# A change to a kernel

A Trainium2 kernel in Tile. Each change is traced through the code before it is run; then its result is given, and at the end why.

## The inputs

From the reference program:

~~~python
D_MODEL = 1024
BATCH = 1
SEQ = 256
DEPTH = 2
D_FF = 2816
NORM_EPS = 1e-6
NSA_HEADS = 8
NSA_KV_HEADS = 2
NSA_GROUP = NSA_HEADS // NSA_KV_HEADS
NSA_HEAD_DIM = 64
CMP_BLOCK = 32
CMP_STRIDE = 16
SEL_BLOCK = 64
SEL_TOPK = 16
WINDOW = 512
Q_BLOCK = 128
ROPE_THETA = 10000.0
FORCE_SCORE = 1e4
SSD_HEADS = 16
SSD_HEAD_DIM = 64
SSD_D_INNER = SSD_HEADS * SSD_HEAD_DIM
SSD_GROUPS = 2
SSD_STATE = 128
SSD_CONV = 4
SSD_CHUNK = 128
SSD_NORM_EPS = 1e-5
RWKV_HEAD_DIM = 64
RWKV_HEADS = D_MODEL // RWKV_HEAD_DIM
DECAY_LORA = 64
AAA_LORA = 64
GATE_LORA = 160
RWKV_GN_EPS = 64e-5
N_EVEN = (DEPTH + 1) // 2
N_ODD = DEPTH // 2
NSA_Q_W = NSA_HEADS * NSA_HEAD_DIM
NSA_KV_W = NSA_KV_HEADS * NSA_HEAD_DIM
SSD_XBC = SSD_D_INNER + 2 * SSD_GROUPS * SSD_STATE
IN_SPLITS = (NSA_Q_W, NSA_KV_W, NSA_KV_W, NSA_KV_W, NSA_KV_W, NSA_KV_W, NSA_KV_W,
             NSA_HEADS * 3, SSD_D_INNER, SSD_XBC, SSD_HEADS)
IN_WIDTH = sum(IN_SPLITS)
MIX_OUT_WIDTH = NSA_Q_W + SSD_D_INNER
def setup_inputs(seed=0):
    out = dict(first_inputs(seed))
    for name, value in second_inputs(seed + 1).items():
        if name != "x":
            out[name + "_2"] = value
    return out
def setup_inputs(seed=0):
    import zlib
    import numpy as np
    out = dict(_drawn_inputs(seed))
    spreads = {}
    factors = {'a_cmp_pe_k': 8.0,
     'a_cmp_pe_v': 8.0,
     'c_w1': 8.0,
     'c_w2': 8.0,
     'c_ln_b': 3.984,
     'norm_g_2': 6.185,
     'lam_q2_2': 8.0,
     'subln_g_2': 8.0,
     'final_g_2': 2.672}
    for name, (base, spread) in spreads.items():
        noise = np.random.default_rng([zlib.crc32(name.encode()), seed]).standard_normal(out[name].shape)
        drawn = base * np.exp(spread * noise) if base else spread * noise
        out[name] = __import__('jax').numpy.asarray(drawn.astype(out[name].dtype))
    for name, factor in factors.items():
        out[name] = (out[name] * factor).astype(out[name].dtype)
    return out
~~~

## The kernel

This version passes the check below. Parts that the changes do not touch are left out, as marked.

~~~python
import itertools
import math
from contextlib import ExitStack
import numpy as np
import concourse.bass as bass
import concourse.tile as tile
from concourse import mybir
F32 = mybir.dt.float32
FR = mybir.dt.float32r
BF = mybir.dt.bfloat16
I32 = mybir.dt.int32
AF = mybir.ActivationFunctionType
OP = mybir.AluOpType
AX = mybir.AxisListType.X
PSUM = bass.MemoryType.PSUM
T = 256
D = 1024
TM = T + 16
F = 2816
KT = D // 128
FT = F // 128
EPS = 1e-6
def _tables():
# ... lines 24 to 55 left out
    c["hcos"] = np.tile(np.cos(ang2), (4, 1))
# ... lines 57 to 61 left out
CTAB = _tables()
PACKS = {
# ... lines 64 to 68 left out
def consts():
    return {f"c_{p}": np.ascontiguousarray(np.concatenate([CTAB[k] for k in ks], 1)) for p, ks in PACKS.items()}
SHARED = {"qr0", "qr1", "kr0", "kr1", "ropeA", "ropeB", "P", "PT", "R", "E", "yt", "xds", "xd", "state", "ecs", "sq", "zs", "vbd", "yh", "yl"}
UW, NRAW, NHL = 1024, 3, 4
# ... lines 73 to 76 left out
class Net:
    def __init__(self, ctx, tc, a):
# ... lines 79 to 81 left out
        self.const = ctx.enter_context(tc.tile_pool(name="const", bufs=1))
        self.io = ctx.enter_context(tc.tile_pool(name="io", bufs=1))
        self.wp = ctx.enter_context(tc.tile_pool(name="wp", bufs=1))
        self.sm = ctx.enter_context(tc.tile_pool(name="sm", bufs=4))
        self.ps = ctx.enter_context(tc.tile_pool(name="ps", bufs=1, space=PSUM))
        self.n = 0
        self.x = [self.io.tile([128, D], F32, name=f"x{t}") for t in range(2)]
# ... lines 89 to 92 left out
    def load_pack(self, p, pool):
        w = sum(CTAB[k].shape[1] for k in PACKS[p])
        t = pool.tile([128, w], F32, name=self.nm("cp"), tag=f"cp{p}")
        self.nc.sync.dma_start(t, self.a[f"c_{p}"])
        o = 0
        for k in PACKS[p]:
            self.ctab[k] = t[:, o:o + CTAB[k].shape[1]]
            o += CTAB[k].shape[1]
    def c(self, name):
        return self.ctab[name]
    def phase(self, pool, nraw=0, nhl=0, tmp=None):
        self.pool, self.nloc, self.unit = pool, (nraw, nhl), 0
        self.tmp, self.local = tmp, None
        self.background, self.rate = [], 0
    def t512(self, name):
        tag, bufs = self.tmp
        return self.pool.tile([128, 512], F32, name=self.nm(name), tag=tag, bufs=bufs)
    def slot(self, tag, dt, common, local):
        if not local or self.unit % (common + local) < common:
            return self.wp.tile([128, UW], dt, name=self.nm(tag), tag=tag, bufs=common)
        if self.local:
            pool, tag, bufs = self.local
            return pool.tile([128, UW], dt, name=self.nm(tag), tag=tag, bufs=bufs)
        return self.pool.tile([128, UW], dt, name=self.nm(tag), tag="x" + tag, bufs=local)
    def tick(self, n):
        while n and self.background:
            try:
                next(self.background[0])
                n -= 1
            except StopIteration:
                self.background.pop(0)
    def drain(self):
        self.tick(1 << 20)
    def nm(self, s):
        self.n += 1
        return f"{s}_{self.n}"
    def psum_p(self):
        return self.psum("pj", 2)
    def psum(self, tag="at", bufs=4):
        return self.ps.tile([128, 512], F32, name=self.nm(tag), tag=tag, bufs=bufs)
    def tr_psum(self):
        return self.psum("tr", 2)
    def small(self, n, tag, dt=F32, bufs=4):
        return self.sm.tile([128, n], dt, name=self.nm(tag), tag=tag, bufs=bufs)
    def weight(self, src, kt, cols, srcs=None, gain=None):
        nc = self.nc
        raw = self.slot("raw", F32, NRAW, self.nloc[0])
        r = raw[:, : kt * cols].rearrange("p (k c) -> p k c", k=kt)
        for dst, s in srcs(r) if srcs else [(r, src)]:
            nc.sync.dma_start(dst, s)
        out = self.split(r, kt, cols, gain)
        self.tick(self.rate)
        return out
# ... lines 146 to 159 left out
    def mm3(self, out, xh, xl, wh, wl, start, stop, w_stationary=False):
        mm = self.nc.tensor.matmul
        if w_stationary:
            mm(out, wh, xh, start=start, stop=False)
            mm(out, wh, xl, start=False, stop=False)
            mm(out, wl, xh, start=False, stop=stop)
        else:
            mm(out, xh, wh, start=start, stop=False)
            mm(out, xh, wl, start=False, stop=False)
            mm(out, xl, wh, start=False, stop=stop)
    def rsqrt_steps(self, y, i, w, p, v, scalar=False):
        V_ = self.nc.vector
        def yyv():
            if scalar:
                V_.scalar_tensor_tensor(w, y, v, y, op0=OP.mult, op1=OP.mult)
            else:
                V_.tensor_tensor(w, y, y, OP.mult)
                V_.tensor_tensor(w, w, v, OP.mult)
        V_.tensor_single_scalar(i, v.bitcast(I32), 1, op=OP.logical_shift_right)
# ... lines 179 to 185 left out
        V_.scalar_tensor_tensor(y, p, 1.875, y, op0=OP.add, op1=OP.mult)
        return y
    def rsqrt(self, v, n, tag="rs"):
        i = self.small(n, tag + "i", I32, 2)
        y, w, p = (self.small(n, tag + c, F32, 2) for c in "ywp")
        return self.rsqrt_steps(y, i, w, p, v, n == 1)
    def rstd_of(self, src, n, eps, tag):
        nc = self.nc
        v = self.small(1, tag + "v", F32, 2)
        if n == 2:
            nc.vector.scalar_tensor_tensor(v, src[:, 0:1], eps, src[:, 1:2], op0=OP.add, op1=OP.add)
        else:
            nc.vector.tensor_scalar(v, src, eps, None, op0=OP.add)
        return self.rsqrt(v, 1, tag)
    def load_const(self):
        nc, a = self.nc, self.a
        for t in range(2):
            nc.sync.dma_start(self.x[t], a["x"][0, t * 128:(t + 1) * 128, :])
        gn = self.const.tile([120, 128], F32, name="gn")
        nc.sync.dma_start(gn[0:96], a["norm_gains"].rearrange("l i (k p) -> (l i k) p", p=128))
        nc.sync.dma_start(gn[96:112], a["norm_g_2"].rearrange("l (k p) -> (l k) p", p=128))
        nc.sync.dma_start(gn[112:120], a["subln_g_2"].rearrange("l (k p) -> (l k) p", p=128))
        p = self.tr_psum()
        nc.tensor.transpose(p[:, :120], gn, self.ident[:120, :120])
        self.gT = self.const.tile([128, 120], F32, name="gT")
        nc.vector.tensor_copy(self.gT, p[:, :120])
    def gain(self, layer, i, k):
        c = (layer * 6 + i) * 8 + k
        return self.gT[:, c:c + 1]
    def rstd_x(self, t):
        nc = self.nc
        ss = self.small(2, f"fss{t}", F32, 2)
        for j in range(2):
            junk = self.io.tile([128, 512], BF, name=self.nm("junk"), tag="junk", bufs=1)
            nc.scalar.activation(junk, self.x[t][:, j * 512:(j + 1) * 512], AF.Square, scale=D ** -0.5, accum_out=ss[:, j:j + 1])
        return self.rstd_of(ss, 2, EPS, f"frs{t}")
# ... lines 222 to 238 left out
    def xT(self, t, layer, i, norm=False):
        nc = self.nc
        if t == 0:
            self.xh = self.io.tile([128, KT, 272], FR, name=self.nm("xh"), tag="xh", bufs=1)
            self.xl = self.io.tile([128, KT, 272], FR, name=self.nm("xl"), tag="xl", bufs=1)
        c = slice(t * 128, (t + 1) * 128)
        def evac(k, p):
            g = self.gain(layer, i, k)
            nc.scalar.activation(self.xh[:, k, c], p, AF.Copy, scale=g)
            nc.vector.scalar_tensor_tensor(self.xl[:, k, c], p, g, self.xh[:, k, c], op0=OP.mult, op1=OP.subtract)
        self.transposed(t, self.rstd_x(t) if norm else None, evac)
    def residual(self, t, banks, layer, i, c):
        nc = self.nc
        ss = self.small(2, "rss", F32, 2)
        hg = [self.t512("hg") for _ in range(2)]
        for j in range(2):
            junk = self.io.tile([128, 512], BF, name=self.nm("junk"), tag="junk", bufs=1)
            nc.scalar.activation(junk, banks[j], AF.Square, scale=D ** -0.5, accum_out=ss[:, j:j + 1])
            nc.vector.scalar_tensor_tensor(hg[j], banks[j], c, self.gb[j], op0=OP.mult, op1=OP.mult)
        r = self.rstd_of(ss, 2, EPS, "res")
        for j in range(2):
            s = slice(j * 512, (j + 1) * 512)
            nc.vector.scalar_tensor_tensor(self.x[t][:, s], hg[j], r, self.x[t][:, s], op0=OP.mult, op1=OP.add)
    def load_gain(self, layer, i):
        self.gb = [self.t512("gb") for _ in range(2)]
        for j in range(2):
            self.nc.sync.dma_start(self.gb[j], self.a["norm_gains"][layer, i, j * 512:(j + 1) * 512].partition_broadcast(128))
    def ffn_pre(self, layer, which):
        gi = 0 if which == 1 else 4
        def pre(t):
            self.xT(t, layer, gi)
            if t == 0:
                self.rstd = [None, None]
            self.rstd[t] = self.rstd_x(t)
        return pre
    def ffn(self, layer, which, nxt):
# ... lines 275 to 279 left out
        with tc.tile_pool(name=self.nm("ffn"), bufs=1) as fp:
# ... lines 281 to 283 left out
            for c in range(6):
                w = 512 if c < 5 else 256
                nt = w // 128
                hth.append(fp.tile([128, nt, T], FR, name=self.nm("hth"), tag=f"hth{c}"))
                htl.append(fp.tile([128, nt, T], FR, name=self.nm("htl"), tag=f"htl{c}"))
# ... lines 289 to 293 left out
                def load(i, u):
                    units[i, u] = self.weight((wg, wu)[i][:, u * kq:(u + 1) * kq, cs], kq, w)
                def run(i, t, k):
                    h, l = units[i, k // kq]
                    tk = slice(t * 128, (t + 1) * 128)
                    self.mm3((gp, up)[i][t][:, :w], self.xh[:, k, tk], self.xl[:, k, tk], h[:, k % kq, :], l[:, k % kq, :], k == 0, k == KT - 1)
# ... lines 300 to 313 left out
                for t in range(2):
                    s = fp.tile([128, 512], F32, name=self.nm("s"), tag="s", bufs=2)
# ... lines 316 to 326 left out
    def chmajor(self, xi, w, nct, evac, n=T):
        for b in range(nct // 2):
            units = [self.weight(w[:, u * 4:(u + 1) * 4, b * 256:(b + 1) * 256], 4, 256) for u in range(2)]
            bank = self.psum_p()
            for q in range(2):
                for k in range(KT):
                    h, l = xi(k)
                    wh, wl = units[k // 4]
                    cs = slice(q * 128, (q + 1) * 128)
                    self.mm3(bank[:, q * 256:(q + 1) * 256], h, l, wh[:, k % 4, cs], wl[:, k % 4, cs], k == 0, k == KT - 1, True)
            evac(b * 2, bank.rearrange("p (q c) -> p q c", q=2))
# ... lines 338 to 354 left out
        def run(k, t, j):
            h, l = units[k]
            tk = slice(t * 128, (t + 1) * 128)
            js = slice(j * 512, (j + 1) * 512)
            xh, xl = xi(k)
            self.mm3(banks[t][j], xh[:, tk], xl[:, tk], h[:, 0, js], l[:, 0, js], k == 0, k == nk - 1)
# ... lines 361 to 394 left out
    def rope_tok(self, pool, out, src, t, off, dims):
# ... lines 396 to 399 left out
        def b(x, extra):
            for _ in range(extra):
                x = x[:, None]
            return x
        tot = int(np.prod(dims))
        A = pool.tile([128, 512], F32, name=self.nm("ropeA"), tag="t2k", bufs=N2K)
        B = pool.tile([128, 512], F32, name=self.nm("ropeB"), tag="t2k", bufs=N2K)
# ... lines 407 to 421 left out
    def m0_pre(self, t):
        self.xT(t, 0, 2, norm=True)
    def mixer0(self, nxt):
# ... lines 425 to 427 left out
        mp = self.ctx2.enter_context(tc.tile_pool(name=self.nm("m0"), bufs=1))
        self.phase(mp, 1, 2, ("t2k", N2K))
        self.load_pack("a", mp)
        def tile_(shape, tag, dt=F32, bufs=1):
            if tag in SHARED:
                tag, bufs = "t2k", N2K
            return mp.tile(shape, dt, name=self.nm(tag), tag=tag, bufs=bufs)
# ... lines 435 to 464 left out
        kbd = tile_([128, 2, 2, T], "kbd")
        nc.gpsimd.memset(kbd, 0.0)
        V = tile_([128, 2, 2, 128], "V")
        gates = tile_([128, 2, 24], "gates")
# ... lines 469 to 509 left out
        def evac_x(ct, bv):
            cb = tile_([128, 2, 259], "cb", bufs=2)
            nc.gpsimd.memset(cb[:, :, 0:3], 0.0)
            nc.scalar.copy(cb[:, :, 3:259], bv)
            for q in range(2):
                c = ct + q
                nc.scalar.activation(xc[:, c, :], bv[:, q, :], AF.Identity, scale=cw[:, 36 + c:37 + c], bias=cbias[:, c:c + 1])
                for i in range(3):
                    nc.vector.scalar_tensor_tensor(xc[:, c, :], cb[:, q, i:i + 256], cw[:, i * 12 + c:i * 12 + c + 1], xc[:, c, :], op0=OP.mult, op1=OP.add)
        oTh = tile_([128, 4, T], "oTh", FR)
        oTl = tile_([128, 4, T], "oTl", FR)
        S = {}
        def attention():
            prep = self.ssd_decays(mp, dtr, pb[:, 1, :], S)
            for _ in self.nsa(mp, kcb, vbd, qT, kbd, V, gates, oTh, oTl, S):
                next(prep, None)
                yield
            yield from prep
        self.background, self.rate = [attention()], 2
        self.chmajor(xi, win[:, :, 2328:3864], 12, evac_x)
# ... lines 530 to 539 left out
        def evac_z(ct, bv):
            nc.scalar.activation(zs[ct // 2], bv, AF.Silu, bias=zero)
# ... lines 542 to 545 left out
        ones = tile_([128, 128], "ones")
        nc.gpsimd.memset(ones, 1.0)
        yh, yl = [], []
        def gated(t):
# ... lines 550 to 582 left out
        def wrows(k, r):
            if k < 4:
                return [(r[v * 64:(v + 1) * 64], wa[v, :, k:k + 1, :]) for v in range(2)]
            return [(r, wb[:, k - 4:k - 3, :])]
        def xo(k, t):
            if k < 4:
                return oTh[:, k, t * 128:(t + 1) * 128], oTl[:, k, t * 128:(t + 1) * 128]
            i = t * 2 + (k - 4) // 4
            return yh[i][:, k % 4, :], yl[i][:, k % 4, :]
# ... lines 592 to 598 left out
    def keys(self, p, kbd, i, t):
        for v in range(2):
            r = slice(v * 64, (v + 1) * 64)
            self.nc.scalar.copy(kbd[r, i, v, t * 128:(t + 1) * 128], p[r, 128 * (i + 1):128 * (i + 2)])
    def compress(self, mp, lhs, w2):
        nc, a = self.nc, self.a
        mm = nc.tensor.matmul
        def tile_(shape, tag, dt=F32, bufs=1):
            return mp.tile(shape, dt, name=self.nm(tag), tag=tag, bufs=bufs)
        kcb = tile_([128, 32], "kcb")
        nc.gpsimd.memset(kcb, 0.0)
        vbd = tile_([128, 8, 64], "vbd")
        for i, n in enumerate("kv"):
            w1 = self.wp.tile([128, 16, 64], F32, name=self.nm("w1"), tag="raw", bufs=NRAW)
# ... lines 613 to 634 left out
    def nsa(self, mp, kcb, vbd, qT, kbd, V, gates, oTh, oTl, S):
        nc, a, tc = self.nc, self.a, self.tc
        mm = nc.tensor.matmul
        def tile_(shape, tag, dt=F32, bufs=1):
            if tag in SHARED:
                tag, bufs = "t2k", N2K
            return mp.tile(shape, dt, name=self.nm(tag), tag=tag, bufs=bufs)
# ... lines 642 to 652 left out
        for t in range(2):
# ... lines 654 to 671 left out
            pcT.append(pc)
            yield
        for t in range(2):
            nk = t + 1
            tk = slice(t * 128, (t + 1) * 128)
            oT = self.psum()
            for br in range(2):
                P = []
                mx = self.small(8, "mx")
                sm = self.small(8, "sm")
                W = nk * 128
                hpb = 512 // W
                for u in range(8 // hpb):
# ... lines 685 to 707 left out
                    S["last"] = pt[:, hpb - 1, 0:1]
                    yield
                for kb in range(nk):
                    PT = []
# ... lines 712 to 721 left out
                    for v in range(2):
                        mm(oT[v * 64:(v + 1) * 64, :], V[:, kb, br, v * 64:(v + 1) * 64], PT[v], start=br == 0 and kb == 0, stop=False)
                    yield
            for j in range(4):
                mm(oT[:, j * 128:(j + 1) * 128], vbd[:, 2 * j:2 * j + 2, :].rearrange("p v d -> p (v d)"), pcT[t], start=False, stop=j == 3)
            ov = oT.rearrange("p (j c) -> p j c", j=4)
            nc.scalar.activation(oTh[:, :, tk], ov, AF.Copy)
            nc.vector.tensor_tensor(oTl[:, :, tk], ov, oTh[:, :, tk], OP.subtract)
            yield
    def softplus(self, x, n, sgn=1.0):
        nc = self.nc
# ... lines 733 to 750 left out
    def ssd_decays(self, mp, dtr, a_log, S):
        nc = self.nc
        mm = nc.tensor.matmul
        def tile_(shape, tag, dt=F32, bufs=1):
            if tag in SHARED:
                tag, bufs = "t2k", N2K
            return mp.tile(shape, dt, name=self.nm(tag), tag=tag, bufs=bufs)
# ... lines 758 to 765 left out
        S["ds"] = tile_([128, 16], "ds")
        yield
        for c in range(2):
            for q in range(4):
                h0 = q * 4
                R = tile_([128, 4, 128], "R", bufs=2)
# ... lines 772 to 776 left out
                if c == 0:
                    nc.vector.tensor_copy(S["ds"][:, h0:h0 + 4], E[:, :, 127])
                yield
        for g in range(2):
            S["ecs", g] = ecs = tile_([128, 4, 128], "ecs")
# ... lines 782 to 787 left out
            nc.scalar.activation(ecs, bank.rearrange("p (i l) -> p i l", i=4), AF.Exp)
            yield
    def ssd(self, mp, xc, dsk, S, c):
        nc = self.nc
        mm = nc.tensor.matmul
        def tile_(shape, tag, dt=F32, bufs=1):
            if tag in SHARED:
                tag, bufs = "t2k", N2K
            return mp.tile(shape, dt, name=self.nm(tag), tag=tag, bufs=bufs)
# ... lines 797 to 804 left out
        for g in range(2):
# ... lines 806 to 809 left out
            nc.vector.tensor_tensor(xd[g], p.rearrange("p (h e) -> p h e", h=8), S["dt"][:, c, g * 8:(g + 1) * 8, None].to_broadcast([128, 8, 64]), OP.mult)
            yield
        if c == 0:
            Bt = tile_([128, 2, 128], "Bt")
# ... lines 814 to 817 left out
        for g in range(2):
            yd = self.psum()
            for q in range(2):
                E = S["E", c, g * 2 + q]
                nc.vector.tensor_tensor(E, E, cbm[:, g:g + 1, :].to_broadcast([128, 4, 128]), OP.mult)
                for i in range(4):
                    h = q * 4 + i
                    mm(yd[(h % 2) * 64:(h % 2) * 64 + 64, (h // 2) * 128:(h // 2 + 1) * 128], xd[g][:, h, :], E[:, i, :], start=True, stop=True)
            yield
            if c == 1:
                yo = self.psum()
# ... lines 829 to 836 left out
            if c == 1:
                nc.vector.tensor_tensor(xc[:, g * 4:(g + 1) * 4, tk], xc[:, g * 4:(g + 1) * 4, tk], yt, OP.add)
            yield
            if c == 0:
                xs = tile_([128, 8, 64], "xds")
# ... lines 842 to 845 left out
                nc.scalar.copy(S["state", g], bank.rearrange("p (h e) -> p h e", h=8))
                yield
    def dbg(self, name, t):
        pass
    def m1_pre(self, t):
        nc = self.nc
        if t == 0:
            self.hp1 = self.io.tile([128, KT, 257], F32, name=self.nm("hp"), tag="xh", bufs=1)
            nc.gpsimd.memset(self.hp1[:, :, 0:1], 0.0)
        def evac(k, p):
            nc.scalar.activation(self.hp1[:, k, 1 + t * 128:129 + t * 128], p, AF.Copy, scale=self.gain(1, 2, k))
        self.transposed(t, self.rstd_x(t), evac)
    def mixer1(self, nxt):
        nc, a, tc = self.nc, self.a, self.tc
        mm = nc.tensor.matmul
        V_, S_ = nc.vector, nc.scalar
        KAP = float(np.exp(-0.5))
        mp = self.ctx2.enter_context(tc.tile_pool(name=self.nm("m1"), bufs=1))
        dp = self.ctx2.enter_context(tc.tile_pool(name=self.nm("m1d"), bufs=1, space=bass.MemoryType.DRAM))
        self.phase(mp, 0, 0, ("r2k", NR2))
        def tile_(shape, tag, dt=F32, bufs=1):
            return mp.tile(shape, dt, name=self.nm(tag), tag=tag, bufs=bufs)
        def s4(shape, name, dt=F32):
            return mp.tile(shape, dt, name=self.nm(name), tag="t4k", bufs=N4K)
        def s2(shape, name, dt=F32):
            return mp.tile(shape, dt, name=self.nm(name), tag="r2k", bufs=NR2)
        def s8(shape, name):
            return mp.tile(shape, F32, name=self.nm(name), tag="t8k", bufs=2)
        wv = lambda n: a[n][0].rearrange("(k p) c -> p k c", p=128)
        prow = s2([96, 128], "prow")
        nc.sync.dma_start(prow[0:48], a["c_mu"][0].rearrange("i (k p) -> (i k) p", p=128))
        for i, n in enumerate(("c_a0", "c_k_k", "c_k_a", "c_ln_g", "c_ln_b")):
            nc.sync.dma_start(prow[48 + 8 * i:56 + 8 * i], a[n][0].rearrange("(k p) -> k p", p=128))
# ... lines 879 to 885 left out
        a0, k_k, k_a, ln_g, ln_b, r_k, ka1 = (par[:, 48 + 8 * i:56 + 8 * i] for i in range(7))
        w2 = s4([65, D], "w2")
        nc.sync.dma_start(w2[0:64], a["c_w2"][0])
        nc.sync.dma_start(w2[64:65], a["c_w0"])
        a2 = s4([128, D], "a2")
        nc.sync.dma_start(a2[64:128], a["c_a2"][0])
        self.load_pack("b", mp)
# ... lines 893 to 899 left out
        xx = self.io.tile([128, KT, T], F32, name=self.nm("xx"), tag="xl", bufs=1)
        lraw = self.wp.tile([128, KT, 128], F32, name=self.nm("lraw"), tag="raw", bufs=NRAW)
# ... lines 902 to 904 left out
        lmu = self.wp.tile([128, KT, 128], F32, name=self.nm("lmu"), tag="raw", bufs=NRAW)
# ... lines 906 to 909 left out
        for i in range(2):
            for q in range(2):
                ks = slice(q * 4, q * 4 + 4)
                src = hp[:, ks, 1:257]
                if i == 1:
                    src = xx[:, ks, :]
                    V_.tensor_tensor(src, hp[:, ks, 0:256], hp[:, ks, 1:257], OP.subtract)
                hi, lo = s4([128, 4, T], "sh", FR), s4([128, 4, T], "sl", FR)
                S_.activation(hi, src, AF.Copy)
                V_.tensor_tensor(lo, src, hi, OP.subtract)
# ... lines 920 to 922 left out
        ua = tile_([128, T], "ua")
        nc.gpsimd.memset(uT[64:65, :], 1.0)
        S_.activation(uT[0:64, :], bank[0:64, 0:T], AF.Tanh)
        S_.copy(ua[64:128, :], bank[64:128, 0:T])
        def mix(i):
            out = []
            def steps():
                for q in range(2):
                    hi, lo = s4([128, 4, T], "mh", FR), s4([128, 4, T], "ml", FR)
                    out.append((hi, lo))
                    for c in range(2):
                        f = s2([128, 2, T], "mf")
                        for k in range(2):
                            kk = q * 4 + c * 2 + k
                            V_.scalar_tensor_tensor(f[:, k, :], xx[:, kk, :], mu[:, i * 8 + kk:i * 8 + kk + 1], hp[:, kk, 1:257], op0=OP.mult, op1=OP.add)
                        cs = slice(c * 2, c * 2 + 2)
                        S_.activation(hi[:, cs], f, AF.Copy)
                        V_.tensor_tensor(lo[:, cs], f, hi[:, cs], OP.subtract)
                        yield
            return (lambda k: (out[k // 4][0][:, k % 4, :], out[k // 4][1][:, k % 4, :])), steps()
        def run(gen):
            for _ in gen:
                pass
# ... lines 946 to 948 left out
        for t in range(2):
            s = s4([128, D], "sg")
            for j in range(2):
                bank = self.psum()
                mm(bank, uT[0:65, t * 128:(t + 1) * 128], w2[:, j * 512:(j + 1) * 512], start=True, stop=True)
                S_.activation(s[:, j * 512:(j + 1) * 512], bank, AF.Sigmoid)
            sg.append(s)
        at = [s4([128, 4, T], "at") for _ in range(2)]
        km = [s4([128, 4, T], "km") for _ in range(2)]
        E1 = [s4([128, 4, 2, 129], "E1") for _ in range(2)]
        xr, gr = mix(0)
        def rates():
            for hb in range(4):
# ... lines 962 to 965 left out
                for q in range(2):
                    ct = hb * 2 + q
                    S_.activation(at[ct // 4][:, ct % 4, :], bank[:, q * 256:(q + 1) * 256], AF.Sigmoid, bias=a0[:, ct:ct + 1])
                    S_.activation(km[ct // 4][:, ct % 4, :], at[ct // 4][:, ct % 4, :], AF.Identity, scale=k_a[:, ct:ct + 1], bias=ka1[:, ct:ct + 1])
                yield
            for hf in range(2):
                Em = s4([128, 4, 2, 128], "Em")
                for c in range(4):
                    ct = hf * 4 + c
# ... lines 975 to 979 left out
                    S_.activation(Em[:, c], bv[:, :, 1:129], AF.Exp, scale=KAP)
                    yield
                e = Em.rearrange("p c t l -> p c (t l)")
                V_.tensor_tensor(at[hf], at[hf], e, OP.mult)
                V_.tensor_tensor(km[hf], km[hf], e, OP.mult)
                yield
            yield from gr
        kt = [s4([128, 4, T], "kt") for _ in range(2)]
        ssb = self.psum()
        def evac_k(ct, bv):
            S_.copy(kt[ct // 4][:, ct % 4:ct % 4 + 2, :], bv)
            sq = s2([128, 2, T], "sq")
            for q in range(2):
                S_.activation(sq[:, q, :], bv[:, q, :], AF.Square, scale=k_k[:, ct + q:ct + q + 1])
                for t in range(2):
                    c = t * 16 + (ct + q) * 2
                    mm(ssb[:, c:c + 2], sq[:, q, t * 128:(t + 1) * 128], hsel, start=True, stop=True)
# ... lines 997 to 999 left out
        def selection():
            x = s2([8, 512], "sel")
            V_.tensor_copy(x.rearrange("p (h e) -> p h e", h=8), self.ident[0:8, 0:8, None].to_broadcast([8, 8, 64]))
            return x
# ... lines 1004 to 1012 left out
        rnT = s2([8, 2, T], "rnT")
        S_.copy(rnT, p[:8].rearrange("p (f t) -> p f t", f=2))
        At = [s4([128, 4, T], "At") for _ in range(2)]
        def padded(src):
            out = []
            for pr in range(2):
                rs = slice(pr * 64, pr * 64 + 64)
                out.append(s4([128, 4, T], "pad"))
                nc.gpsimd.memset(out[pr][64 - pr * 64:128 - pr * 64], 0.0)
                S_.copy(out[pr][rs], src[rs])
            return out
        nB, kp = [], []
        ND = s8([128, 32, 64], "ND")
        N12b = s4([128, 16, 64], "N12")
        sD = dp.tile([4, 32, 32, 32], F32, name=self.nm("sD"), tag="sD")
        sX = dp.tile([4, 32, 32, 32], F32, name=self.nm("sX"), tag="sX")
        sT = dp.tile([4, 32, 32, 32], F32, name=self.nm("sT"), tag="sT")
        for hf in range(2):
            for c in range(0, 4, 2):
                p = self.tr_psum()
                for q in range(2):
                    ct = hf * 4 + c + q
                    mm(p[:, q * 256:(q + 1) * 256], sel[:, (c + q) * 128:(c + q + 1) * 128], rnT[:, hf], start=True, stop=True)
                for q in range(2):
                    ct = hf * 4 + c + q
                    V_.scalar_tensor_tensor(At[hf][:, c + q, :], kt[hf][:, c + q, :], k_k[:, ct:ct + 1], p[:, q * 256:(q + 1) * 256], op0=OP.mult, op1=OP.mult)
            V_.scalar_tensor_tensor(at[hf], At[hf], -1.0, at[hf], op0=OP.mult, op1=OP.mult)
            nB.append(padded(at[hf]))
            for t in range(2):
                kk1 = At[hf][:, :, t * 128:(t + 1) * 128]
                V_.tensor_tensor(kk1, kk1, E1[hf][:, :, t, 0:128], OP.mult)
            for t in range(2):
                tk = slice(t * 128, (t + 1) * 128)
                for pr in range(2):
                    bank = self.psum()
                    for c in range(4):
                        mm(bank[:, c * 128:(c + 1) * 128], nB[hf][pr][:, c, tk], At[hf][:, c, tk], start=True, stop=True)
                    bv = bank.rearrange("p (c t) -> p c t", c=4)
                    u0 = hf * 8 + pr * 4
                    for b in range(2):
                        bs = slice(b * 64, b * 64 + 64)
                        S_.copy(ND[bs, t * 16 + u0:t * 16 + u0 + 4, :], bv[bs, :, bs])
                    S_.copy(N12b[t * 64:t * 64 + 64, u0:u0 + 4, :], bv[0:64, :, 64:128])
        for b in range(4):
            bs = slice(b * 32, b * 32 + 32)
            nc.gpsimd.dma_start(sD[b].rearrange("u s t -> s u t"), ND[bs, :, (b % 2) * 32:(b % 2) * 32 + 32])
        for hf in range(2):
            V_.tensor_tensor(kt[hf], kt[hf], km[hf], OP.mult)
        LX = s8([128, 2, 32, 32], "LX")
        EL, XE = LX[:, 0], LX[:, 1]
        nc.gpsimd.memset(XE, 0.0)
        nc.gpsimd.memset(XE.rearrange("p s t -> p (s t)")[:, 0:1024:33], 1.0)
        tmp = tile_([128, 256], "etmp")
        def inverses():
            nc.gpsimd.dma_start(EL, sD.rearrange("b u s t -> (b u) s t"))
            for t in range(31, 0, -1):
                w = 32 - t
                tv = tmp[:, 0:t * w].rearrange("p (s w) -> p s w", s=t)
                V_.tensor_tensor(tv, EL[:, 0:t, t:t + 1].to_broadcast([128, t, w]), XE[:, t:t + 1, t:32].to_broadcast([128, t, w]), OP.mult)
                V_.tensor_tensor(XE[:, 0:t, t:32], XE[:, 0:t, t:32], tv, OP.add)
                yield
        Rt = [s4([128, 4, T], "Rt") for _ in range(2)]
        def evac_r(ct, bv):
            hf, c = ct // 4, ct % 4
            bvt = bv.rearrange("p q (t l) -> p q t l", t=2)
            for t in range(2):
                V_.tensor_tensor(Rt[hf][:, c:c + 2, t * 128:(t + 1) * 128], bvt[:, :, t, :], E1[hf][:, c:c + 2, t, 1:129], OP.mult)
        xv, gv = mix(3)
        self.background, self.rate = [gv, inverses()], 1
        self.chmajor(xr, wv("c_w_r"), 8, evac_r)
        scs = self.small(8, "scs")
        for hf in range(2):
            V_.reciprocal(scs[:, hf * 4:hf * 4 + 4], E1[hf][:, :, 1, 0])
            V_.tensor_tensor(scs[:, hf * 4:hf * 4 + 4], scs[:, hf * 4:hf * 4 + 4], E1[hf][:, :, 0, 128], OP.mult)
        for hf in range(2):
            kp.append(padded(kt[hf]))
        VT = [s4([128, 4, T], "VT") for _ in range(2)]
        def evac_v(ct, bv):
            S_.copy(VT[ct // 4][:, ct % 4:ct % 4 + 2, :], bv)
        self.rate = 3
        self.chmajor(xv, wv("c_w_v"), 8, evac_v)
        self.drain()
        V_.tensor_copy(EL, XE.rearrange("p s t -> p t s"))
        nc.gpsimd.dma_start(sX.rearrange("b u s t -> (b u) s t"), XE)
        nc.gpsimd.dma_start(sT.rearrange("b u s t -> (b u) s t"), EL)
        xg, gg = mix(5)
        run(gg)
        lg = [self.weight(wv("c_g1")[:, u * 4:u * 4 + 4, :], 4, 160) for u in range(2)]
        gTa, gTb = s2([128, T], "gTa"), s2([128, T], "gTb")
        g2a, g2b = (self.wp.tile([128, D], F32, name=self.nm("g2"), tag="raw", bufs=NRAW) for _ in range(2))
        for x in (gTb, g2b):
            for r0, r1 in ((32, 64), (64, 128)):
                nc.gpsimd.memset(x[r0:r1], 0.0)
        nc.sync.dma_start(g2a, a["c_g2"][0, 0:128])
        nc.sync.dma_start(g2b[0:32], a["c_g2"][0, 128:160])
        for c0, n, dst in ((0, 128, gTa), (128, 32, gTb)):
            bank = self.psum_p()
            for k in range(KT):
                h, l = xg(k)
                wh, wl = lg[k // 4]
                self.mm3(bank[:n, 0:T], h, l, wh[:, k % 4, c0:c0 + n], wl[:, k % 4, c0:c0 + n], k == 0, k == KT - 1, True)
            S_.activation(dst[:n], bank[:n, 0:T], AF.Sigmoid)
        Vc = [s4([128, D], "Vc") for _ in range(2)]
        for t in range(2):
            for hf in range(2):
# ... lines 1118 to 1122 left out
        for ct in range(0, 8, 2):
# ... lines 1124 to 1129 left out
            V_.tensor_tensor(P2[hf][:, c:c + 2, :], VT[hf][:, c:c + 2, :], bank.rearrange("p (q c) -> p q c", q=2), OP.mult)
        P1 = [s4([128, 4, T], "P1") for _ in range(2)]
        for hb in range(4):
            bank = self.psum_p()
# ... lines 1134 to 1142 left out
        def ui(t, h):
            hf, c, pr = h // 8, (h % 8) // 2, h % 2
            return hf * 8 + pr * 4 + c
        def pairs(t, hf, L, R, m, out):
            tk = slice(t * 128, (t + 1) * 128)
            for pr in range(2):
                bank = self.psum_p()
                bv = bank.rearrange("p (c t) -> p c t", c=4)
                for c in range(4):
                    mm(bv[:, c], L[hf][pr][:, c, tk], R[hf][:, c, tk], start=True, stop=True)
                V_.tensor_tensor(out[:, pr], bv, m2[:, m:m + 1, :].to_broadcast([128, 4, 128]), OP.mult)
            return out
# ... lines 1155 to 1158 left out
        def sw(name):
            return self.wp.tile([128, 2, 4, 128], F32, name=self.nm(name), tag=next(wtag), bufs=NHL)
        def drive(t, hf):
            KA = pairs(t, hf, kp, At, 0, sw("KA"))
            bank = self.psum_p()
            for i, c, pr in hds:
                mm(bank[:, i * 64:(i + 1) * 64], KA[:, pr, c, :], v(t, hf, i), start=True, stop=True)
            Rs[t, hf] = s2([128, 512], "Rs")
            S_.copy(Rs[t, hf], bank)
        for hf in range(2):
            drive(0, hf)
        for hf in range(2):
            KR[0, hf] = pairs(0, hf, kp, Rt, 1, sw("KR"))
            MB[0, hf] = pairs(0, hf, nB, Rt, 1, sw("MB"))
        X64 = s8([128, 32, 64], "X64")
        T32 = s4([128, 32, 32], "T32")
        nc.gpsimd.memset(X64, 0.0)
        for b in (0, 2, 1, 3):
            if b % 2 == 0:
                nc.gpsimd.dma_start(T32[b * 32:b * 32 + 32], sT[b].rearrange("u s t -> s u t"))
            nc.gpsimd.dma_start(X64[b * 32:b * 32 + 32, :, (b % 2) * 32:(b % 2) * 32 + 32], sX[b].rearrange("u s t -> s u t"))
        for t in range(2):
            us = slice(t * 16, t * 16 + 16)
            U = s2([128, 16, 32], "U")
            for b in range(2):
                lo, hi = slice(b * 64, b * 64 + 32), slice(b * 64 + 32, b * 64 + 64)
                bank = self.psum()
                bv = bank.rearrange("p (u s) -> p u s", u=16)
                for u in range(16):
                    mm(bv[hi, u, :], ND[lo, t * 16 + u, 32:64], T32[lo, t * 16 + u, :], start=True, stop=True)
                S_.copy(U[hi], bv[hi])
                bank = self.psum()
                bv = bank.rearrange("p (u s) -> p u s", u=16)
                for u in range(16):
                    mm(bv[lo, u, :], U[hi, u, :], X64[hi, t * 16 + u, 32:64], start=True, stop=True)
                V_.tensor_copy(X64[lo, us, 32:64], bv[lo])
        N12 = [N12b[0:64], s4([64, 16, 64], "N12")]
        nc.gpsimd.dma_start(N12[1], N12b[64:128])
        S1 = [s2([128, 4, 2, 64], "S1") for _ in range(2)]
        for hf in range(2):
            nc.gpsimd.memset(S1[hf], 0.0)
        Y = {}
        sel = selection()
        def chain(t, hf):
            tk = slice(t * 128, (t + 1) * 128)
            rs_ = Rs[t, hf]
            if t == 0:
                BK = sw("BK").rearrange("p m c e -> p m (c e)")
                Bt, Kt = BK[:, 0], BK[:, 1]
                for src, dst in ((nB, Bt), (kp, Kt)):
                    for pr in range(2):
                        p = self.tr_psum()
# ... lines 1211 to 1214 left out
            else:
# ... lines 1216 to 1218 left out
                V_.tensor_tensor(rs_, rs_, bank, OP.add)
                yield
            SA = s2([128, 512], "SA")
            bank = self.psum()
            lo, hi = slice(0, 64), slice(64, 128)
            for i, c, pr in hds:
                es = slice(i * 64, (i + 1) * 64)
                mm(bank[lo, es], X64[lo, t * 16 + ui(t, hf * 8 + i), :], rs_[lo, es], start=True, stop=True)
            S_.copy(SA[lo], bank[lo])
            yield
            for i, c, pr in hds:
                es = slice(i * 64, (i + 1) * 64)
                mm(bank[hi, es], N12[t][:, ui(t, hf * 8 + i), :], SA[lo, es], start=True, stop=True)
            V_.tensor_tensor(rs_[hi], rs_[hi], bank[hi], OP.add)
            yield
            bank = self.psum()
            for i, c, pr in hds:
                es = slice(i * 64, (i + 1) * 64)
                mm(bank[hi, es], X64[hi, t * 16 + ui(t, hf * 8 + i), :], rs_[hi, es], start=True, stop=True)
            S_.copy(SA[hi], bank[hi])
            yield
            if t == 0:
                stb = self.psum()
# ... lines 1242 to 1246 left out
                for pr in range(2):
                    rs = slice(pr * 64, pr * 64 + 64)
                    V_.tensor_tensor(S1[hf][rs, :, pr, :], stb[rs, 0:256].rearrange("p (c e) -> p c e", c=4), scs[rs, hf * 4:hf * 4 + 4, None].to_broadcast([64, 4, 64]), OP.mult)
                yield
            yb = self.psum()
            for c in range(4):
# ... lines 1253 to 1255 left out
                for M, W in ((KR, None), (MB, SA)):
                    for pr in range(2):
                        i = c * 2 + pr
                        L = v(t, hf, i) if W is None else W[:, i * 64:(i + 1) * 64]
                        mm(o[pr * 64:pr * 64 + 64], L, M[t, hf][:, pr, c, :], start=t == 0 and W is None, stop=W is not None)
            Y[t, hf] = yb
        yh, yl = ([s4([128, 4, T], "y", FR) for _ in range(2)] for _ in range(2))
        def finish(t, hf):
            tk = slice(t * 128, (t + 1) * 128)
# ... lines 1265 to 1285 left out
        def both(t):
            gs = [chain(t, hf) for hf in range(2)]
            while gs:
                for g in list(gs):
                    try:
                        next(g)
                    except StopIteration:
                        gs.remove(g)
        both(0)
        big = [self.io.tile([128, 2, 2, 4, 128], F32, name=self.nm("KB"), tag=t, bufs=1) for t in ("xh", "xl")]
# ... lines 1296 to 1325 left out
    def hy_pre(self, t):
        nc, a = self.nc, self.a
        V_, S_ = nc.vector, nc.scalar
        if t == 0:
            self.hT = self.io.tile([128, KT, TM], F32, name=self.nm("hT"), tag="xh", bufs=1)
            hx = self.io.tile([128, KT * 272], F32, name=self.nm("hx"), tag="xl", bufs=1)
            self.rb0, meta, self.ones = hx[:, 1024:1024 + TM], hx[:16, 0:1024], hx[:, 1536:1664]
            nc.sync.dma_start(meta, a["meta_tokens_2"])
            nc.gpsimd.memset(self.ones, 1.0)
            p = self.tr_psum()
            for k in range(KT):
                nc.tensor.transpose(p[:, k * 16:(k + 1) * 16], meta[:, k * 128:(k + 1) * 128], self.ident[:16, :16])
            V_.tensor_copy(self.hT[:, :, 0:16], p[:, 0:128].rearrange("p (k c) -> p k c", k=8))
            ss = self.small(2, "fss0", F32, 2)
            nc.gpsimd.memset(ss, 0.0)
            for j in range(2):
                junk = self.io.tile([128, 512], BF, name=self.nm("junk"), tag="junk", bufs=1)[:16]
# ... lines 1343 to 1352 left out
    def bcast(self, r, n, c0):
        nc = self.nc
        dg = self.small(128, "dg", F32, 2)
        nc.vector.tensor_scalar(dg[:n, :n], self.ident[:n, :n], r[:n], None, op0=OP.mult)
        p = self.tr_psum()
        nc.tensor.matmul(p[:, :n], self.ones[:n], dg[:n, :n], start=True, stop=True)
        nc.scalar.copy(self.rb0[:, c0:c0 + n], p[:, :n])
    def hybrid_setup(self):
        nc, a, tc = self.nc, self.a, self.tc
        V_, S_ = nc.vector, nc.scalar
        hpool = self.hp_ = self.ctx2.enter_context(tc.tile_pool(name=self.nm("hyb"), bufs=1))
        def tile_(shape, tag, dt=F32, bufs=1):
            return hpool.tile(shape, dt, name=self.nm(tag), tag=tag, bufs=bufs)
# ... lines 1366 to 1392 left out
        for pr in range(2):
            nc.gpsimd.memset(self.kbd[64 - pr * 64:128 - pr * 64, :, pr, :], 0.0)
    def hybrid(self, layer, out):
        nc, a, tc = self.nc, self.a, self.tc
        mm = nc.tensor.matmul
        V_, S_ = nc.vector, nc.scalar
        hpool = self.hp_
        def tile_(shape, tag, dt=F32, bufs=1):
            return hpool.tile(shape, dt, name=self.nm(tag), tag=tag, bufs=bufs)
# ... lines 1402 to 1415 left out
        def proj(c0, n, evac, t0=0):
            units = [self.weight(win[:, u * 4:(u + 1) * 4, c0:c0 + n], 4, n) for u in range(2)]
            for q in range((n + 127) // 128):
                w = min(128, n - q * 128)
                bank = self.psum_p()
                for k in range(KT):
                    wh, wl = units[k // 4]
                    cs = slice(q * 128, q * 128 + w)
                    self.mm3(bank[:w, t0:TM], xh[:, k, t0:], xl[:, k, t0:], wh[:, k % 4, cs], wl[:, k % 4, cs], k == 0, k == KT - 1, True)
                evac(q, bank[:w, t0:TM])
# ... lines 1426 to 1431 left out
        def evac_v0(q, b):
            vraw.append(tile_([128, TM], "vraw", bufs=4))
            S_.copy(vraw[-1], b)
        def values(w, c, vt):
            p = self.tr_psum()
            for i, (t0, n) in enumerate(kblk):
                nc.tensor.transpose(p[:n, i * 128:(i + 1) * 128], vt[:, t0:t0 + n], self.ident)
            cs = slice(c * 128, (c + 1) * 128)
            S_.copy(Vt[:, w, 1:3, cs], p[:, 128:384].rearrange("p (i c) -> p i c", i=2))
            S_.copy(Vt[:16, w, 0, cs], p[:16, 0:128])
# ... lines 1442 to 1452 left out
        def rope(bank, outs, t0):
            sw = tile_([128, TM], "sw", bufs=2)[:, t0:]
            for q in range(4):
                o = (q ^ 1) * 32
                S_.copy(sw[q * 32:(q + 1) * 32], bank[o:o + 32])
            A = tile_([128, TM], "ra", bufs=2)[:, t0:]
            V_.tensor_tensor(A, bank, cosr[:, t0:], OP.mult)
            V_.tensor_tensor(sw, sw, sinr[:, t0:], OP.mult)
            for rs, dst in outs:
                V_.tensor_tensor(dst[rs], A[rs], sw[rs], OP.add)
        lo, hi, al = slice(0, 64), slice(64, 128), slice(0, 128)
        def evac_q(c):
            return lambda q, b: rope(b, [(al, qT[:, c + q, q0:])], q0)
        def evac_k(c):
            return lambda q, b: rope(b, [(lo, kbd[:, c + q, 0, :]), (hi, kbd[:, c + q, 1, :])], 0)
        def evac_fq(c):
            return lambda q, b: V_.tensor_tensor(qT[:, c + q, q0:], b, rb[:, q0:], OP.mult)
        def evac_fk(c):
            def f(q, b):
                V_.tensor_tensor(kbd[lo, c + q, 0, :], b[lo], rb[lo], OP.mult)
                V_.tensor_tensor(kbd[hi, c + q, 1, :], b[hi], rb[hi], OP.mult)
            return f
        def evac_v(w, c):
            def f(q, b):
                vt = tile_([128, TM], "vT", bufs=2)
                V_.tensor_tensor(vt, b, rb, OP.mult)
                values(w, c + q, vt)
            return f
        NC = []
        def decays():
# ... lines 1483 to 1486 left out
            fx = tile_([128, 24], "fx")
            nc.gpsimd.memset(fx, 0.0)
            for i, (t0, n) in enumerate(toks):
                nc.tensor.transpose(p[:n, i * 8:i * 8 + 8], lg[:, t0:t0 + n], self.ident[:8, :8])
# ... lines 1491 to 1502 left out
        def scores(o, s, t0, n, k1):
            w, ct, j = s // 8, s // 2, s % 2
            mm(o[:, 0:k1], qT[:, ct, t0:t0 + n], kbd[:, ct, j, 0:k1], start=True, stop=False)
            if w:
                for x in NC:
                    mm(o[:, 0:k1], self.sel[:, s - 8, :n], x[:, 0:k1], start=False, stop=False)
            mm(o[:, k1 - n:k1], self.idb[:n, :n], self.negb[:n, :n], start=False, stop=True)
        def first_rows(w):
# ... lines 1511 to 1526 left out
            PT = tile_([16, 8, 16], "PAT", bufs=2)
# ... lines 1528 to 1532 left out
        def probs(s, r):
# ... lines 1534 to 1536 left out
            P = tile_([128, 416], "P", bufs=5)
# ... lines 1538 to 1545 left out
        def unit(w, c, PT):
            ct = w * 4 + c
            r = [self.small(2, "ur") for _ in range(2)]
            P = [probs(ct * 2 + j, r[j]) for j in range(2)]
# ... lines 1550 to 1591 left out
        PT = None if last else first_rows(0)
# ... lines 1593 to 1612 left out
        PT = None if last else first_rows(1)
# ... lines 1614 to 1616 left out
        def evac_z(c):
            def f(q, b):
                z = zs[c + q] = tile_([128, TM], "z", bufs=8)
                V_.tensor_tensor(z[:, q0:], b, rb[:, q0:], OP.mult)
                S_.activation(z[:, q0:], z[:, q0:], AF.Silu)
            return f
# ... lines 1623 to 1645 left out
        def run(k, t, j):
            h, l = units[k]
            tk = slice(16 + t * 128, 144 + t * 128)
            js = slice(j * 512, (j + 1) * 512)
            self.mm3(banks[t][j], yh[:, k, tk], yl[:, k, tk], h[:, 0, js], l[:, 0, js], k == 0, k == KT - 1)
            if k == 0:
                for i in range(4):
                    mm(banks[t][j][:, i * 128:(i + 1) * 128], hT[:, j * 4 + i, tk], self.ident, start=False, stop=False)
# ... lines 1654 to 1659 left out
        for t in range(2):
# ... lines 1661 to 1664 left out
            for j in range(2):
                junk = self.io.tile([128, 512], BF, name=self.nm("junk"), tag="junk", bufs=1)
# ... lines 1667 to 1672 left out
    def rsqrt_wide(self, tile_, v, tag, q0=0):
        i = tile_([128, TM], "ri", I32)[:, q0:]
        y, w, p = tile_([128, TM], tag)[:, q0:], tile_([128, TM], "rw")[:, q0:], tile_([128, TM], "rp")[:, q0:]
        return self.rsqrt_steps(y, i, w, p, v[:, q0:])
def build(tc, a, out):
    with ExitStack() as ctx:
# ... lines 1679 to 1683 left out
        n.ffn(0, 1, n.m0_pre)
        with ExitStack() as n.ctx2:
            n.mixer0(n.ffn_pre(0, 2))
        n.ffn(0, 2, n.ffn_pre(1, 1))
        n.ffn(1, 1, n.m1_pre)
        with ExitStack() as n.ctx2:
            n.mixer1(n.ffn_pre(1, 2))
        n.ffn(1, 2, n.hy_pre)
        with ExitStack() as n.ctx2:
            n.hybrid_setup()
            for layer in range(2):
                n.hybrid(layer, out[0])
def kernel(**inputs):
# ... lines 1697 to 1700 left out
    for name, v in {**inputs, **consts()}.items():
        v = np.ascontiguousarray(v)
        arrays[f"in_{name}_dram"] = v
        args[name] = nc.dram_tensor(f"in_{name}_dram", v.shape, mybir.dt.from_np(v.dtype), kind="ExternalInput").ap()
    out = nc.dram_tensor("out_0_dram", (1, T, D), F32, kind="ExternalOutput").ap()
# ... lines 1706 to 1710 left out
~~~

## The check

Each version is built for the chip and then run in the instruction-level simulator with its race detector on. The run must end, and the outputs must be finite and agree with the reference within bounds. A version can fail by a data race, a semaphore race, a deadlock, NaN or inf, wrong values, a read of memory that it has not written, or a refusal by the build. The simulator fills memory that was never written with NaN and refuses most reads of bytes that still belong to an earlier tile. Tile gives a tile its slot at its first write; tiles of one tag take their slots in the order in which the code first writes them, while other ready work may be reordered; a deadlock over slots is found when the kernel is built. The race detector takes semaphore waits and drains, with what follows from them, as order. Queue order serves between TensorE's matmuls and transposes, except in the row-tile case below; on another engine it does not order a compute instruction's write after an earlier compute instruction's read, whatever the distance. It also counts as data races, when nothing orders them, two engines on one PSUM bank and 32-partition quadrant, reads included; two matmuls from different row tiles of one tiling mode into one bank and quadrant; and two Pool instructions in which different Q7 cores both read or both write the same 16 partitions, the cores being counted from each operand's start partition. A wait on an engine's compute instruction covers its earlier compute instructions. Most reads of SBUF or PSUM bytes last written under another tensor's name are refused, padding included.

## Change 1, to the kernel above

~~~diff
--- before.py
+++ after.py
@@ -861,7 +861,6 @@
         V_, S_ = nc.vector, nc.scalar
         KAP = float(np.exp(-0.5))
         mp = self.ctx2.enter_context(tc.tile_pool(name=self.nm("m1"), bufs=1))
-        dp = self.ctx2.enter_context(tc.tile_pool(name=self.nm("m1d"), bufs=1, space=bass.MemoryType.DRAM))
         self.phase(mp, 0, 0, ("r2k", NR2))
         def tile_(shape, tag, dt=F32, bufs=1):
             return mp.tile(shape, dt, name=self.nm(tag), tag=tag, bufs=bufs)
@@ -1024,9 +1023,6 @@
         nB, kp = [], []
         ND = s8([128, 32, 64], "ND")
         N12b = s4([128, 16, 64], "N12")
-        sD = dp.tile([4, 32, 32, 32], F32, name=self.nm("sD"), tag="sD")
-        sX = dp.tile([4, 32, 32, 32], F32, name=self.nm("sX"), tag="sX")
-        sT = dp.tile([4, 32, 32, 32], F32, name=self.nm("sT"), tag="sT")
         for hf in range(2):
             for c in range(0, 4, 2):
                 p = self.tr_psum()
@@ -1053,9 +1049,6 @@
                         bs = slice(b * 64, b * 64 + 64)
                         S_.copy(ND[bs, t * 16 + u0:t * 16 + u0 + 4, :], bv[bs, :, bs])
                     S_.copy(N12b[t * 64:t * 64 + 64, u0:u0 + 4, :], bv[0:64, :, 64:128])
-        for b in range(4):
-            bs = slice(b * 32, b * 32 + 32)
-            nc.gpsimd.dma_start(sD[b].rearrange("u s t -> s u t"), ND[bs, :, (b % 2) * 32:(b % 2) * 32 + 32])
         for hf in range(2):
             V_.tensor_tensor(kt[hf], kt[hf], km[hf], OP.mult)
         LX = s8([128, 2, 32, 32], "LX")
@@ -1064,7 +1057,10 @@
         nc.gpsimd.memset(XE.rearrange("p s t -> p (s t)")[:, 0:1024:33], 1.0)
         tmp = tile_([128, 256], "etmp")
         def inverses():
-            nc.gpsimd.dma_start(EL, sD.rearrange("b u s t -> (b u) s t"))
+            for b in range(4):
+                bs = slice(b * 32, b * 32 + 32)
+                V_.transpose(out=EL[bs].rearrange("u s t -> u t s"), in_=ND[bs, :, (b % 2) * 32:(b % 2) * 32 + 32].rearrange("s u t -> s t u"))
+            yield
             for t in range(31, 0, -1):
                 w = 32 - t
                 tv = tmp[:, 0:t * w].rearrange("p (s w) -> p s w", s=t)
@@ -1092,9 +1088,14 @@
         self.rate = 3
         self.chmajor(xv, wv("c_w_v"), 8, evac_v)
         self.drain()
-        V_.tensor_copy(EL, XE.rearrange("p s t -> p t s"))
-        nc.gpsimd.dma_start(sX.rearrange("b u s t -> (b u) s t"), XE)
-        nc.gpsimd.dma_start(sT.rearrange("b u s t -> (b u) s t"), EL)
+        X64 = s8([128, 32, 64], "X64")
+        T32 = s4([128, 32, 32], "T32")
+        nc.gpsimd.memset(X64, 0.0)
+        for b in (0, 2, 1, 3):
+            bs = slice(b * 32, b * 32 + 32)
+            if b % 2 == 0:
+                V_.transpose(out=T32[bs].rearrange("t u s -> t s u"), in_=XE[bs])
+            V_.transpose(out=X64[bs, :, (b % 2) * 32:(b % 2) * 32 + 32].rearrange("s u t -> s t u"), in_=XE[bs].rearrange("u s t -> u t s"))
         xg, gg = mix(5)
         run(gg)
         lg = [self.weight(wv("c_g1")[:, u * 4:u * 4 + 4, :], 4, 160) for u in range(2)]
@@ -1170,13 +1171,6 @@
         for hf in range(2):
             KR[0, hf] = pairs(0, hf, kp, Rt, 1, sw("KR"))
             MB[0, hf] = pairs(0, hf, nB, Rt, 1, sw("MB"))
-        X64 = s8([128, 32, 64], "X64")
-        T32 = s4([128, 32, 32], "T32")
-        nc.gpsimd.memset(X64, 0.0)
-        for b in (0, 2, 1, 3):
-            if b % 2 == 0:
-                nc.gpsimd.dma_start(T32[b * 32:b * 32 + 32], sT[b].rearrange("u s t -> s u t"))
-            nc.gpsimd.dma_start(X64[b * 32:b * 32 + 32, :, (b % 2) * 32:(b % 2) * 32 + 32], sX[b].rearrange("u s t -> s u t"))
         for t in range(2):
             us = slice(t * 16, t * 16 + 16)
             U = s2([128, 16, 32], "U")
@@ -1193,7 +1187,7 @@
                     mm(bv[lo, u, :], U[hi, u, :], X64[hi, t * 16 + u, 32:64], start=True, stop=True)
                 V_.tensor_copy(X64[lo, us, 32:64], bv[lo])
         N12 = [N12b[0:64], s4([64, 16, 64], "N12")]
-        nc.gpsimd.dma_start(N12[1], N12b[64:128])
+        nc.scalar.dma_start(N12[1], N12b[64:128])
         S1 = [s2([128, 4, 2, 64], "S1") for _ in range(2)]
         for hf in range(2):
             nc.gpsimd.memset(S1[hf], 0.0)
~~~

### Trace

1. The diff, hunk by hunk.
 - The DRAM pool `dp` goes, and with it `sD`, `sX`, `sT`.
 - The four Pool DMAs `ND -> sD` go.
 - In `inverses()`, the load `EL <- sD` becomes four `V_.transpose` from `ND` to `EL`, then a new `yield`.
 - After `self.drain()`, the copy `EL <- XE^T` and the DMAs to `sX` and `sT` go. `X64` (tag `t8k`), `T32` (tag `t4k`), the memset of `X64` and six transposes out of `XE` come in.
 - After `MB[0, hf]`, the old allocations of `X64` and `T32`, the memset and the six loads go.
 - The DMA into `N12[1]` moves from the gpsimd to the scalar queue.

2. Indices of the first transposes. Is `EL` the same as before? Before: `sD[b][u,s,t] = ND[32b+s, u, off+t]` with off = (b%2)*32, and `EL[32b+u, s, t] = sD[b][u,s,t]`. Now the input view is (s; t, u) and the output view (u; t, s). The Trainium skill says the VectorE transpose works on independent 32×32 blocks. With 32 partitions and 32 innermost elements, each t is one block, so out[u, t, s] = in[s, t, u], that is `EL[32b+u, s, t] = ND[32b+s, u, off+t]`. For b=0, 1 and 3, off is 0, 32 and 32, and partitions start at 0, 32 and 96 on both sides. The values agree.

3. Indices of `T32`. Before: `sT[b][u,s,t] = XE[32b+u, t, s]`, so `T32[32b+s, u, t] = XE[32b+u, t, s]`. Now the output view (t; s, u) takes blocks s of `XE[bs]` as (u; s, t): `T32[32b+t, u, s] = XE[32b+u, s, t]`. Renaming s and t gives the same equation. It is written for b=0 and b=2 only, partitions 0-31 and 64-95. The reader `T32[lo, ...]` uses lo = 0-31 and 64-95, so every byte read is written.

4. Indices of `X64`. Before: `X64[32b+s, u, off+t] = XE[32b+u, s, t]`. Now the output (s; t, u) is taken from (u; t, s): block t gives out[s, t, u] = in[u, t, s] = `XE[32b+u, s, t]`. Equal. The memset covers the quarters not written, under the same name.

5. Legality of the operands. All are F32 in SBUF, with 32 partitions starting on a quadrant boundary. Each has 32×32 = 1024 elements in the free dimensions, in two free dimensions with steps such as 64 and 1 elements, all within a partition row. Each instruction has a single SBUF input, so the two-input quadrant hazard does not arise. The Trainium skill says only that both dimensions divide by 32, and 32 and 1024 do. Whether the builder accepts a three-dimensional pattern there is not settled by the printed lines.

6. The generator. `inverses()` had 31 yields, t=31 to t=1, and now has 32. Both `chmajor` calls tick it, and `self.drain()` runs the rest before `XE` is read. For t=31, w=1, tv holds 31 elements; t=16 gives 16×16 = 256, the size of `tmp`; t=1 gives 31. The extra yield only delays later steps by one tick.

7. Waits that leave with the removed DMAs. The DRAM round trips carried RAW order `ND -> sD -> EL` and `XE -> sX -> X64`. The new reads of `ND` follow the `S_.copy(ND[...])` writes on ScalarE as tracked tile dependencies, and Tile puts the cross-engine wait there. `XE` is written and read on VectorE with tracked tiles too. `N12[1] <- N12b[64:128]` on the scalar queue is a plain copy at the same point, and its dependencies are tracked in the same manner.

8. Slots of tag `t8k`. The allocator is `def s8(shape, name): ... tag="t8k", bufs=2`, and the diff does not alter it. In code order the printed first writes are `ND` (the `S_.copy(ND[...])`), `LX` (the memset of `XE = LX[:, 1]`), then `X64` (`nc.gpsimd.memset(X64, 0.0)`). `ND` takes slot 0 and `LX` slot 1, so `X64` needs one of the two released. Can either be released before the memset?

9. `LX` first. In the old code its last accesses were the DMAs `sX <- XE` and `sT <- EL`, which stand before the memset of `X64`, and nothing after it touches `LX`. So `LX` was free and `X64` took its slot. In the new code `V_.transpose(out=X64[bs, ...], in_=XE[bs]...)` reads `XE`, half of `LX`, and writes `X64`. It must follow the memset of `X64`, whose bytes it overwrites in part. Release of `LX` therefore waits for an instruction that waits for `X64` to have a slot. `LX` cannot serve.

10. `ND` then. Its last printed readers are `mm(bv[hi, u, :], ND[lo, t * 16 + u, 32:64], T32[lo, t * 16 + u, :], ...)`, for t=0,1 and b=0,1. These stand after `X64`, but they need only `ND` and `T32`, and `T32` comes from `XE` without `X64`. Could the scheduler bring all four groups forward, free `ND`, and then place `X64`?

11. That path, tested on PSUM. Each group writes a fresh `bank = self.psum()`, tag `at`, 4 slots. For t=0, b=0 the first bank takes the `ND` products and is copied to `U[hi]`. The next `at` bank is first written by `mm(bv[lo, u, :], U[hi, u, :], X64[hi, t * 16 + u, 32:64], ...)`, which reads `X64`. For b=1 the third bank takes the next `ND` products. Tiles of one tag are first written in code order, so the third bank cannot receive its first write before the second, and the second waits for `X64`. Hence the `ND` reads for t=0, b=1 (`ND[64:96, ...]`), and both groups of t=1, cannot run before `X64` exists.

12. The cycle closes. `X64` waits for the slot of `ND` or `LX`. `LX` waits for the transposes into `X64`. `ND` waits for matmuls in the third and later `at` banks, which wait for the second bank, which waits for `X64`. No reordering of other ready work breaks it, since every edge is a data dependency, a slot release or the order within a tag. Left-out lines can add users of `t8k` but cannot remove these reads.

13. The remaining place: `T32` moved earlier in tag `t4k`. N4K is in a left-out line, so its slot pressure cannot be totalled. It can only add to the waiting.

14. Weighing. The transposes compute the former values, and the lost DMA waits are covered by tracked dependencies. The fault that is certain on every schedule is the third live `t8k` tile against two slots, found when the build schedules the slots. An earlier refusal of the transpose's operand pattern is possible, but no printed line supports it. The forecast is a deadlock over slots at build.

Verdict before the run: it deadlocks (chance of passing: 4 in 100).

### Result

The version deadlocked.

~~~text
DeadlockException: Deadlock detected!
Tile X64_1586_8272 (needed by I-8274, InstMemset from kernel.py::1093) is waiting for a slot of tag 't8k' of pool 'm1_1379' (bufs=2); all of that tag's slots are held by LX_1511_7657, ND_1493_7551.
Tile whi_1748_9211 (needed by I-9213, InstActivation from kernel.py::154) is waiting for a slot of tag 'whi' of pool 'wp' (bufs=4); all of that tag's slots are held by BK_1668_8725, KR_1638_8515, KR_1644_8541, whi_1745_9205.
Tile raw_1756_9227 (needed by I-9228, InstDMACopy from kernel.py::142) is waiting for a slot of tag 'raw' of pool 'wp' (bufs=3); all of that tag's slots are held by raw_1747_9209, raw_1750_9215, raw_1753_9221.
If the tiles on a line above must be live at the same time, raise bufs= for their tag or give some of them another tag.
  line 1700, in kernel: with tile.TileContext(nc) as tc:
~~~

## Trying a fix

Steps 8 to 12 found this fault: `X64_1586_8272`, wanted by memset I-8274, is the third live tile of tag `t8k` with bufs=2, held by `LX_1511_7657` and `ND_1493_7551`. The `whi` and `raw` lines are likely later work queued behind it. A repair has to end the reads of `LX` before the first write of `X64`.

~~~diff
--- before.py
+++ after.py
@@ -1089,12 +1089,16 @@
         self.chmajor(xv, wv("c_w_v"), 8, evac_v)
         self.drain()
-        X64 = s8([128, 32, 64], "X64")
+        XS = self.wp.tile([128, 32, 32], F32, name=self.nm("XS"), tag="raw", bufs=NRAW)
         T32 = s4([128, 32, 32], "T32")
-        nc.gpsimd.memset(X64, 0.0)
         for b in (0, 2, 1, 3):
             bs = slice(b * 32, b * 32 + 32)
             if b % 2 == 0:
                 V_.transpose(out=T32[bs].rearrange("t u s -> t s u"), in_=XE[bs])
-            V_.transpose(out=X64[bs, :, (b % 2) * 32:(b % 2) * 32 + 32].rearrange("s u t -> s t u"), in_=XE[bs].rearrange("u s t -> u t s"))
+            V_.transpose(out=XS[bs].rearrange("s u t -> s t u"), in_=XE[bs].rearrange("u s t -> u t s"))
+        X64 = s8([128, 32, 64], "X64")
+        nc.gpsimd.memset(X64, 0.0)
+        for b in range(4):
+            bs = slice(b * 32, b * 32 + 32)
+            V_.tensor_copy(X64[bs, :, (b % 2) * 32:(b % 2) * 32 + 32], XS[bs])
         xg, gg = mix(5)
         run(gg)
~~~

All six transposes now end in `XS` and `T32`, so `LX` is released without `X64`, whose memset takes that slot. `XS` fills one existing `raw` slot of 1024 F32 values and is freed by four copies, so no tag grows. The message names no tile waiting in `t4k`, which speaks for the early `T32`. What remains is what the deadlock may have hidden: the values that the transposes give on three-dimensional patterns, or a race. Chance of passing: 80 in 100.

The patched version passed the check.

The run confirms that three `t8k` tiles fit two slots once `LX` ends in `XS` and `T32`, and that the transposed values agree; it was not made on a chip. The patch cures the fault and keeps the DRAM round trip away. It gives up the direct transposes into `X64`: four VectorE copies are added, and `XS` holds a `raw` slot meanwhile. The move of the `N12[1]` DMA to the scalar queue was not tested alone. The demand before the run, that a repair has to end the reads of `LX` before the first write of `X64`, is too strict: the message also names a larger `bufs` or another tag, and whether SBUF has room for either is not shown by the printed lines.

## Why change 1 failed

A tile's slot is freed only after its last access, and a new tile takes a slot at its first write. So the last reader of one of the two holders has to come free without the new tile. The two slots come from `bufs=2` in `s8`. Before the change, the DMAs `sX <- XE` and `sT <- EL` ended the life of `LX` ahead of the memset of `X64`, and DRAM carried the data across.

On a chip. The build stops while the instructions are being ordered, so no program exists and nothing reaches a chip.

The trace in hindsight. The forecast was right, and by the true cause. Steps 8 and 9 decided it, and steps 10 to 12 closed the other way out, through `ND`.

Step 5 left open whether the builder takes the three-dimensional transpose patterns. The patched version keeps such patterns and passes, so they are accepted. The same pass bears out the values of steps 2 and 3. For step 4 it bears out the same index map, now written to `XS` and copied into `X64`. Step 13 could not total `t4k`, since `N4K` is in a left-out line; the patched version allocates `T32` at the same early point and builds, so its slot suffices there.

To carry over. When a change moves a tile's first write or last read, as here where a direct on-chip copy replaces a round trip through DRAM, count the tiles of each tag concerned that must now live together against its `bufs`, and follow the last reader of each holder.
